# A change to a kernel

A Trainium2 kernel in raw Bass. Each change is traced through the code before it is run; then its result is given, and at the end why.

## The inputs

From the reference program:

~~~python
D_MODEL = 1024
BATCH = 1
SEQ = 256
DEPTH = 1
POOL_GROUPS = 4
POOL_WINDOWS = (2, 4, 8, 16)
POOL_GROUP_W = 128
POOL_W = POOL_GROUPS * POOL_GROUP_W
POOL_OUT_GROUP_W = D_MODEL // POOL_GROUPS
ATTN_HEADS = 16
HEAD_DIM = 64
ATTN_W = ATTN_HEADS * HEAD_DIM
Q_BLOCK = 128
N_BRANCH = 2
IN_W = POOL_W + 3 * ATTN_W + ATTN_HEADS + N_BRANCH * D_MODEL
PEER_HEADS = 8
N_KEYS = 128
N_EXPERTS = N_KEYS * N_KEYS
PEER_HALF = 128
PEER_KEY_DIM = 2 * PEER_HALF
PEER_TOPK = 16
TOK_CHUNK = 128
N_MOD = 6
EPS = 1e-6
NEG_INF = -1e30
DEPTH_2 = 2
N_A_LAYERS = DEPTH_2 // 2
N_B_LAYERS = DEPTH_2 - N_A_LAYERS
D_FF = 2816
RWKV_HEAD = 64
RWKV_HEADS = D_MODEL // RWKV_HEAD
LORA_DECAY = 64
LORA_AAA = 64
LORA_GATE = 160
RWKV_LN_EPS = 64e-5
N_SHIFT_MIX = 6
DIFF_HEAD = 64
DIFF_HEADS = D_MODEL // (2 * DIFF_HEAD)
DIFF_V_HEAD = 2 * DIFF_HEAD
NORM_EPS = 1e-6
SUBLN_EPS = 1e-5
_drawn_inputs = setup_inputs
def setup_inputs(seed=0):
    out = dict(first_inputs(seed))
    for name, value in second_inputs(seed + 1).items():
        if name != "x":
            out[name + "_2"] = value
    return out
def setup_inputs(seed=0):
    import zlib
    import numpy as np
    out = dict(_drawn_inputs(seed))
    spreads = {}
    factors = {'norm1_g': 3.675,
     'pool_scale': 4.824,
     'norm2_g': 8.656,
     'ffn_norm_2': 3.25,
     'mix_norm_2': 4.357,
     'rwkv_w1_2': 7.176,
     'rwkv_w2_2': 6.918,
     'rwkv_a0_2': 4.648,
     'rwkv_k_k_2': 64.0,
     'rwkv_k_a_2': 8.0,
     'rwkv_ln_g_2': 64.0,
     'rwkv_ln_b_2': 64.0,
     'kv_norm_2': 44.414,
     'k_norm_2': 52.389,
     'diff_q_norm_2': 64.0,
     'diff_subln_2': 64.0,
     'diff_lambda_2': 3.587}
    for name, (base, spread) in spreads.items():
        noise = np.random.default_rng([zlib.crc32(name.encode()), seed]).standard_normal(out[name].shape)
        drawn = base * np.exp(spread * noise) if base else spread * noise
        out[name] = __import__('jax').numpy.asarray(drawn.astype(out[name].dtype))
    for name, factor in factors.items():
        out[name] = (out[name] * factor).astype(out[name].dtype)
    return out
~~~

## The kernel

This version passes the check below. Parts that the changes do not touch are left out, as marked.

~~~python
import math
from contextlib import ExitStack
import concourse.bass as bass
from concourse import mybir
F32 = mybir.dt.float32
F32R = mybir.dt.float32r
U32 = mybir.dt.uint32
I32 = mybir.dt.int32
ALU = mybir.AluOpType
ACT = mybir.ActivationFunctionType
AXX = mybir.AxisListType.X
P = 128
D = 1024
T = 256
KT = D // P
TT = T // P
WRING = 3
SLOTW = 2048
CW = SLOTW // KT
# ... lines 20 to 34 left out
BASE, NSLOTS = {}, 0
for _name, _count in PHASES:
    BASE[_name] = NSLOTS
# ... lines 38 to 49 left out
        self.engine, self.done, self.count = engine, done, 0
# ... lines 51 to 56 left out
def build_program(nc, A, out):
    ctx = ExitStack()
    with ctx:
# ... lines 60 to 62 left out
        def S(name):
            if name not in sems:
                sems[name] = ctx.enter_context(nc.semaphore(name))
            return sems[name]
# ... lines 67 to 70 left out
        hf = sb("hf", [P, KT, T])
        hh = sb("hh", [P, KT, T], F32R)
        hl = sb("hl", [P, KT, T], F32R)
# ... lines 74 to 77 left out
        ident = sb("ident", [P, P])
# ... lines 79 to 89 left out
        bank = [ctx.enter_context(nc.psum_tensor(f"bank{i}", [P, 512], F32)) for i in range(8)]
# ... lines 91 to 157 left out
        def load_slot(sp, n, i, src):
            if not (isinstance(n, int) and n < WRING):
                sp.wait_ge(S("w_lo"), n - (WRING - 1))
# ... lines 161 to 185 left out
        def ffn_sp(sp, f):
            base = BASE[f"ffn{f}"]
            w_in = A["ffn_w_in_2"][f // 2, f % 2].rearrange("(k p) c -> p k c", p=P)
            w_out = A["ffn_w_out_2"][f // 2, f % 2].rearrange("(a p) d -> p a d", p=P)
# ... lines 190 to 203 left out
        def split_hi(act, n, i, loaded):
            act.wait_ge(S(f"w_loaded{i}"), loaded)
            if not (isinstance(n, int) and n < WRING):
                act.wait_ge(S("slot_done"), n - (WRING - 1))
            act.activation(w_hi[i][:, :], w_raw[i][:, :], ACT.Copy).then_inc(S("w_hi"), 1)
        def split_lo(dve, n, i):
            dve.wait_ge(S("w_hi"), n + 1)
            dve.tensor_tensor(w_lo[i][:, :], w_raw[i][:, :], w_hi[i][:, :].bitcast(F32), ALU.subtract)\
               .then_inc(S("w_lo"), 1)
        class HiStream:
            def __init__(self, act):
                self.act, self.next = act, 0
            def upto(self, n):
                while self.next <= min(n, NSLOTS - 1):
                    m = self.next
                    split_hi(self.act, m, m % WRING, 16 * (m // WRING + 1))
                    self.next += 1
        class LoStream:
            def __init__(self, dve):
                self.dve, self.next = dve, 0
            def upto(self, n):
# ... lines 225 to 231 stand in the diff
            pe.wait_ge(S("w_lo"), n + 1)
# ... lines 233 to 238 stand in the diff
                            lhs, rhs = wp[:, k, part * P:(part + 1) * P], ap[:, k, :]
                        else:
                            lhs, rhs = ap[:, k, part * P:(part + 1) * P], wp[:, k, :]
                        mm = pe.matmul(b[:, part * CW:(part + 1) * CW], lhs, rhs, start=(k == 0 and m == 0),
                                       stop=(k == KT - 1 and m == 2))
            mm.then_inc(S("slot_done"), 1)
# ... lines 245 to 248 left out
        def norm_parts(n):
            if n in (0, 2):
                parts = [[(tt, slice(0, D))] for tt in range(TT)]
            elif n in (1, 4, 8):
# ... lines 253 to 256 left out
        def norm_squares(act, n):
            seen = [0] * TT
            for ready, pieces in norm_parts(n):
                if n > 0:
                    act.wait_ge(S("x_ready"), ready)
# ... lines 262 to 266 left out
        def norm_act(act, n, hi):
            if n > 0:
                norm_squares(act, n)
            if n in SPLIT:
                for kp in range(4):
                    act.wait_ge(S("norm_hf"), 4 * n + kp + 1)
                    act.activation(hh[:, 2 * kp:2 * kp + 2, :], hf[:, 2 * kp:2 * kp + 2, :], ACT.Copy)\
                       .then_inc(S("norm_hh"), 1)
# ... lines 275 to 287 left out
        def keep_warm(pe, products, b=2):
            for _ in range(products):
                pe.matmul(bank[b][:, 0:T], ident[:, :], ones[:, :], start=True, stop=True)
        def norm_pe(pe, n):
            ready = norm_parts(n)
            if n == 0:
                pe.wait_ge(S("x_loaded"), 16)
            for kp in range(4):
                if n > 0:
                    pe.wait_ge(S("x_ready"), ready[kp][0] if len(ready[0][1]) > 1 else XREADY[n])
                for k in (2 * kp, 2 * kp + 1):
                    for tt in range(TT):
                        mm = pe.transpose(bank[4 + kp][:, (k % 2) * T + tt * P:(k % 2) * T + (tt + 1) * P],
                                          x[:, tt, k * P:(k + 1) * P], ident[:, :])
                mm.then_inc(S("norm_tr"), 1)
            pe.wait_ge(S("norm_rstd"), n + 1)
            for tt in range(TT):
                mm = pe.matmul(bank[3][:, tt * P:(tt + 1) * P], stat[:, 4 + tt:5 + tt].to_broadcast([P, P]), ident[:, :],
# ... lines 306 to 312 stand in the diff
            dve.wait_ge(S("norm_row"), n + 1)
            for kp in range(4):
                dve.wait_ge(S("norm_tr"), 4 * n + kp + 1)
                if scale is None:
                    dve.tensor_tensor(hf[:, 2 * kp:2 * kp + 2, :], bank[4 + kp][:, :].rearrange("p (a t) -> p a t", a=2),
                                      norm_row.unsqueeze(1).to_broadcast([P, 2, T]), ALU.mult)\
                       .then_inc(S("norm_scaled"), 1)
                    continue
                for k in (2 * kp, 2 * kp + 1):
                    src = bank[4 + kp][:, (k % 2) * T:(k % 2 + 1) * T]
                    v = dve.scalar_tensor_tensor(out=hf[:, k, :], in0=src, scalar=scale(k), in1=norm_row,
                                                 op0=ALU.mult, op1=ALU.mult)
                v.then_inc(S("norm_hf"), 1)
            if n > 0:
                norm_rest(dve, n)
        def norm_modulate(dve, n):
            dve.wait_ge(S("mod_dve"), MOD_DVE[f"scale{n}"])
            for kp in range(4):
# ... lines 331 to 334 left out
                v.then_inc(S("norm_hf"), 1)
        def norm_split(dve, n):
            for half in range(2):
                dve.wait_ge(S("norm_hh"), 4 * SPLIT.index(n) + 2 * half + 2)
                k0 = 4 * half
                dve.tensor_tensor(hl[:, k0:k0 + 4, :], hf[:, k0:k0 + 4, :], hh[:, k0:k0 + 4, :].bitcast(F32),
                                  ALU.subtract).then_inc(S("act_split"), 1)
        def norm_rest(dve, n):
            if n < 2:
                norm_modulate(dve, n)
            if n in SPLIT:
                norm_split(dve, n)
        SPLIT = [0, 1, 2, 4, 5, 6, 7, 8]
# ... lines 348 to 369 stand in the diff
                                           ap[:, k, :], start=(k == 0 and m == 0), stop=(k == KT - 1 and m == 2))
                mm.then_inc(S("slot_done"), 1)
            def down(n, i, r, first, last):
                pe.wait_ge(S("w_lo"), n + 1)
                pe.wait_ge(S("ffn_act"), i + (FTILES * f + 1))
                wh = w_hi[r][:, :].rearrange("p (a d) -> p a d", a=2)
                wl = w_lo[r][:, :].rearrange("p (a d) -> p a d", a=2)
                for tt in range(TT):
                    for half in range(2):
                        for a in range(2):
                            rows = slice(a * T + tt * P, a * T + (tt + 1) * P)
                            for m, (ap, wp) in enumerate(((act_hi, wh), (act_lo, wh), (act_hi, wl))):
                                mm = pe.matmul(bank[4 + 2 * tt + half][:, :], ap[:, rows],
                                               wp[:, a, half * 512:(half + 1) * 512],
                                               start=(first and a == 0 and m == 0), stop=(last and a == 1 and m == 2))
                mm.then_inc(S("slot_done"), 1)
            def step(i, first):
                n = i * 3 + (base + 2)
# ... lines 388 to 394 stand in the diff
                step(i, False)
            down(base + 32, FTILES - 1, (base + 32) % WRING, False, True)
        def ffn_act(act, f, hi):
            base = BASE[f"ffn{f}"]
            norm_act(act, {0: 2, 1: 4, 2: 6, 3: 8}[f], hi)
            hi.upto(base + 1)
            def silu(i, n):
# ... lines 402 to 404 left out
                act.activation(silu_g, bank[2][:, :], ACT.Silu).then_inc(S("ffn_silu"), 1)
            def act_round(i, n):
                act.wait_ge(S("ffn_mult"), i + (FTILES * f + 1))
                act.wait_ge(S("slot_done"), n)
                act.activation(act_hi[:, :], act_f, ACT.Copy).then_inc(S("ffn_act_hi"), 1)
# ... lines 410 to 431 left out
        def ffn_dve(dve, f, lo):
# ... lines 433 to 436 left out
            def mult(i, n):
                dve.wait_ge(S("ffn_silu"), i + (FTILES * f + 1))
# ... lines 439 to 468 left out
            for tt in range(TT):
                for half in range(2):
                    part = x[:, tt, half * 512:(half + 1) * 512]
# ... lines 472 to 548 left out
        def setup_pe(pe):
            pe.wait_ge(S("consts"), CONSTS["ident"])
            pe.wait_ge(S("c_loaded"), 16)
            pe.transpose(bank[4][:, 0:KT], c_rows, ident[0:KT, 0:KT]).then_inc(S("setup_tr"), 1)
# ... lines 553 to 605 left out
            return o
        WIN = BASE["w_in"]
# ... lines 608 to 617 stand in the diff
                    mod_turn_pe(pe, (n - 1) // 8)
                if n == WIN + 1:
                    for k in range(KT):
                        mm = pe.matmul(bank[2][0:HEADS, 0:T], w_f[:, k, :], hf[:, k, :], start=(k == 0),
# ... lines 622 to 625 left out
            for g in range(4):
                for half in range(2):
                    mm = pe.matmul(bank[4 + g][:, half * T:(half + 1) * T], w_pool[:, g, half * P:(half + 1) * P],
# ... lines 629 to 632 left out
            for b in range(2):
                pe.wait_ge(S(f"proj_free{b}"), projection_number(U0) // 2)
# ... lines 635 to 656 left out
            def values(h):
                po = DH * (h % 2)
                pe.wait_ge(S("att_pT"), h + 1)
                if h % 2 == 0 and h >= 4:
                    pe.wait_ge(S("att_out"), h // 2 - 1)
# ... lines 662 to 666 left out
            for h in range(HEADS + 4):
                if h < HEADS:
                    scores(h)
                if h < 3:
                    keep_warm(pe, 3, 7)
                if 3 <= h <= HEADS + 2:
# ... lines 673 to 682 stand in the diff
            o = Order(act, S("act_order"))
            act.wait_ge(S("forget_z"), 1)
# ... lines 685 to 690 left out
            act.activation(mask_r, amask[:, :], ACT.Copy).then_inc(S("att_consts"), 1)
            act.wait_ge(S("consts"), CONSTS["ident"])
            act.activation(ident_r, ident[:, :], ACT.Copy).then_inc(S("att_consts"), 1)
            act.wait_ge(S("cumf"), 2)
            act.activation(negf_hi, negf, ACT.Copy).then_inc(S("att_consts"), 1)
        def block1_gate_out(act, n):
            j = n - WIN
            if Q0 <= n < K0:
                b, free = evac_ready(act, n)
                act.activation(qT[:, 2 * j:2 * j + 2, :], b[:, :], ACT.Copy, scale=DH ** -0.5).then_inc(free, 1)
# ... lines 701 to 706 left out
        def block1_act(act, hi):
# ... lines 708 to 712 left out
            for n in range(WIN, WIN + 22):
                hi.upto(n + 2)
                if n == WIN + 3:
                    forget_softplus(act)
                block1_gate_out(act, n)
            def exps(h):
# ... lines 719 to 721 left out
                for qt in range(TT):
                    keys = slice(P * qt, P * qt + P * (qt + 1))
# ... lines 724 to 726 left out
            def copy_out(h):
                act.wait_ge(S("att_turned"), h + 1)
# ... lines 729 to 742 stand in the diff
        def forget_sums(dve, o):
            dve.wait_ge(S("forget_logits"), 1)
# ... lines 745 to 748 left out
            o(dve.tensor_tensor(logf, logf, ftmp, ALU.subtract))
# ... lines 750 to 754 left out
            dve.tensor_tensor(negf_lo, negf, negf_hi.bitcast(F32), ALU.subtract).then_inc(S("att_consts"), 1)
# ... lines 756 to 777 left out
        def block1_dve(dve, lo, o):
# ... lines 779 to 811 left out
            def gate(k):
                dve.wait_ge(S("att_pv"), 2 * k + 2)
                dve.tensor_tensor(hf[:, k, :], bank[6 + k % 2][:, 0:T], gb[:, k, :], ALU.mult).then_inc(S("att_gated"), 1)
                dve.wait_ge(S("att_gated"), k + 1)
                dve.tensor_tensor(hf[:, k, :], hf[:, k, :], ga[:, k, :], ALU.add).then_inc(S("att_out"), 1)
            for h in range(HEADS + 6):
                if h < HEADS:
                    row_max(h)
                if 1 <= h <= HEADS:
# ... lines 821 to 829 stand in the diff
            src = upool
            for b, free in ((projection_number(U0) % 2, projection_number(U0) // 2 + 1),
                            (projection_number(U0 + 1) % 2, projection_number(U0 + 1) // 2 + 1)):
# ... lines 833 to 840 left out
            for g, w in enumerate(POOL_WINDOWS):
                s = win[:, g % 2, g, :]
                dve.scalar_tensor_tensor(out=pooled[:, g, 16:T], in0=s[:, 16:T], scalar=1.0 / w, in1=upool[:, g, 16:T],
                                         op0=ALU.mult, op1=ALU.subtract)
                o(dve.tensor_tensor(s[:, 0:16], s[:, 0:16], inv_count[:, g, :], ALU.mult))
            o.wait()
            for g in range(4):
# ... lines 848 to 853 stand in the diff
                lo.upto(base + j + 2)
                b, free = evac_ready(dve, base + j)
                two = b[:, :].rearrange("p (a t) -> p a t", a=TT)
                part = x[:, :, j * CW:(j + 1) * CW]
                if gate_bc is not None:
                    dve.tensor_tensor(tmp[:, j % 2], two, gate_bc[:, j * CW:(j + 1) * CW].unsqueeze(1)
                                      .to_broadcast([P, TT, CW]), ALU.mult).then_inc(free, 1)
                    dve.wait_ge(free, projection_number(base + j) // 2 + 1)
                    dve.tensor_tensor(part, part, tmp[:, j % 2], ALU.add).then_inc(S("x_ready"), 1)
                else:
                    dve.tensor_tensor(part, part, two, ALU.add).then_inc(free, 1)
                    dve.wait_ge(free, projection_number(base + j) // 2 + 1)
                    dve.sem_inc(S("x_ready"), 1)
        QRY = BASE["query"]
# ... lines 868 to 899 left out
        def unit_columns(u):
            return slice(u * TOPK, (u + 1) * TOPK)
        EARLY_HEADS = 4
        V0_DONE = P + LAG
        def keys_pe(pe):
            pe.wait_ge(S("keys"), 16)
            for g in range(4):
                for j in range(4):
                    mm = pe.transpose(bank[4 + g][:, j * P:(j + 1) * P], keys_rows[:, 4 * g + j, :], ident[:, :])
                mm.then_inc(S("keys_tr"), 1)
# ... lines 910 to 924 stand in the diff
                    pe.wait_ge(S("key_scores_read"), h - 1)
                for tt in range(TT):
                    for i in range(2):
                        c = (tt * 2 + i) * P
                        mm = pe.matmul(bank[2 + h % 2][:, c:c + P], query[:, h % 2, i, tt * P:(tt + 1) * P],
# ... lines 930 to 936 stand in the diff
            for i in range(STEPS):
                unit, at = divmod(i, TOPK)
                if at == 4 and unit < PEER_HEADS - EARLY_HEADS:
                    project(pe, QRY + unit + EARLY_HEADS, hh, hl, "F")
                if at == 9 and unit <= PEER_HEADS - EARLY_HEADS:
                    key_scores(unit + EARLY_HEADS - 1)
                if i >= LAG:
# ... lines 944 to 947 left out
                    for half in range(2):
                        mm = pe.matmul(bank[4 + 2 * tt + half][:, :], diag[:, turn % RROWS, :],
                                       ring_rows[turn % RROWS][:, half * 512:(half + 1) * 512],
                                       start=(r % P == 0), stop=True, skip_group_check=True)
                    mm.then_inc(S(f"row_used{turn % RROWS}"), 1)
        def keys_act(act):
            for g in range(4):
                act.wait_ge(S("keys_tr"), g + 1)
                act.activation(keysT[:, 4 * g:4 * g + 4, :], bank[4 + g][:, :], ACT.Copy).then_inc(S("keysT"), 1)
        def peer_act(act, hi):
            norm_act(act, 1, hi)
            for tt in range(TT):
                for half in range(2):
                    act.wait_ge(S("h2tok_tr"), 2 * tt + half + 1)
                    act.activation(h2tok[:, tt, half * 512:(half + 1) * 512], bank[4 + 2 * tt + half][:, :], ACT.Copy)\
                       .then_inc(S("h2tok"), 1)
            def query_out(h):
# ... lines 965 to 967 left out
                act.activation(query[:, h % 2], b[:, :], ACT.Copy).then_inc(S("query"), 1)
# ... lines 969 to 1044 left out
        def top16(dve, o, values, tops, indices):
            n = range(len(values))
            for b in range(2):
                part = slice(8 * b, 8 * b + 8)
# ... lines 1049 to 1100 left out
        def peer_dve(dve, lo, o):
# ... lines 1102 to 1117 left out
            def add_experts(tt):
                row_consumed(dve, v_turn(tt * P + P - 1))
                for half in range(2):
                    part = slice(half * 512, (half + 1) * 512)
# ... lines 1122 to 1156 left out
        RKV = BASE["rkv"]
        dx, gate_fm = fm(bigs(0)), fm(bigs(0))
        mixed = [fm(bigs(1)), fm(bigs(2))]
        rT, kkT, keyT, vrw, sig, aT = fm(bigs(3)), fm(bigs(1)), fm(bigs(4)), tm(bigs(5)), fm(bigs(6)), fm(bigs(7))
        scratch, kk_squares, growth = fm(bigs(2)), fm(aux[:, 0:SLOTW]), fm(aux[:, 2 * SLOTW:3 * SLOTW])
# ... lines 1162 to 1228 left out
        def head_sums_pe(pe, i, squares):
            pe.wait_ge(S("head_squares"), 4 * (i + 1))
            for k in range(KT):
                half, i = k // 4, k % 4
# ... lines 1233 to 1251 left out
        def head_scale_dve(dve, i, values, gain):
            for kp in range(4):
                dve.wait_ge(S("head_spread"), 4 * i + kp + 1)
                part = values[:, 2 * kp:2 * kp + 2, :]
                dve.scalar_tensor_tensor(out=part, in0=part, scalar=gain, in1=bank[4 + kp][:, :]
                                         .rearrange("p (a t) -> p a t", a=2), op0=ALU.mult, op1=ALU.mult)\
# ... lines 1258 to 1274 stand in the diff
                                   start=(k == 0), stop=(k == KT - 1))
            mm.then_inc(S("lora_mid"), 1)
            for m in range(3):
                pe.wait_ge(S("lora_act"), m + 1)
                for kp in range(4):
# ... lines 1280 to 1282 left out
                    for k in (2 * kp, 2 * kp + 1):
                        o_ = bank[4 + q % 2][:, (k % 2) * T:(k % 2 + 1) * T]
                        cols = slice(k * P, (k + 1) * P)
# ... lines 1286 to 1291 left out
            pe.wait_ge(S("act_split"), SPLITS["mix_k"])
            for n in range(RKV + 4, RKV + 8):
                project(pe, n, hh, hl, "F")
            pe.wait_ge(S("act_split"), SPLITS["mix_v"])
# ... lines 1296 to 1319 left out
            for b in range(2):
                pe.wait_ge(S(f"proj_free{b}"), (projection_number(RKV + 12) + 1 - b) // 2)
# ... lines 1322 to 1326 left out
            keep_warm(pe, 26)
            pe.wait_ge(S("mix_normed"), 1)
            pe.wait_ge(S("bonus_v"), 1)
            for kp in range(4):
                for b, src in ((4 + kp, y_tok), (kp, bigs(5))):
                    for k in (2 * kp, 2 * kp + 1):
                        for tt in range(TT):
# ... lines 1334 to 1344 stand in the diff
            xin, u = vecs[g]
            if st > 0 or pr > 0:
# ... lines 1347 to 1351 left out
            tok = slice(tt * P, (tt + 1) * P)
            for i in range(4):
                h, k = 8 * qq + 2 * i + g, 4 * qq + i
                ch = slice(g * DH, (g + 1) * DH)
# ... lines 1356 to 1425 left out
        def wkv_dve(dve):
# ... lines 1427 to 1430 left out
            for pr, (tt, qq) in enumerate(PAIRS):
                for st in range(STAGES):
                    for g in range(2):
# ... lines 1434 to 1458 left out
                        elif st == 6:
                            dve.tensor_copy(mDt, b[1])
                            v = dve.tensor_tensor(heads(mK), heads(b[3]), each(up_incl), ALU.mult)
                        elif st == 7:
                            dve.tensor_tensor(heads(mD2t), heads(b[3]), each(up_incl), ALU.mult)
                            v = dve.tensor_tensor(u, u, b[1][:, 0:T], ALU.add)
                        elif st in (8, 9):
# ... lines 1466 to 1470 left out
                        v.then_inc(S("wkv_dve"), 1)
# ... lines 1472 to 1481 stand in the diff
                act.activation(rT[:, 2 * j:2 * j + 2, :], b[:, :], ACT.Copy).then_inc(free, 1)
# ... lines 1483 to 1485 left out
            act.activation(mid_a, bank[3][LORA:2 * LORA, 0:T], ACT.Copy).then_inc(S("lora_act"), 1)
            mix_hi(1, 5)
# ... lines 1488 to 1490 left out
            for q in range(12):
# ... lines 1492 to 1498 stand in the diff
                        a = act.activation(gate_fm[:, k, :], src, ACT.Copy)
# ... lines 1500 to 1502 left out
                if q == 3:
                    hi.upto(RKV + 6)
            act.wait_ge(S("act_split"), SPLITS["mix_k"])
            for j in range(4):
                hi.upto(RKV + 4 + j + 2)
                b, free = evac_ready(act, RKV + 4 + j)
                act.activation(keyT[:, 2 * j:2 * j + 2, :], b[:, :], ACT.Copy)
                for k in (2 * j, 2 * j + 1):
                    src = b[:, (k % 2) * T:(k % 2 + 1) * T]
                    act.activation(kkT[:, k, :], src, ACT.Copy, scale=col("k_k", k))
# ... lines 1513 to 1519 left out
            act.wait_ge(S("act_split"), SPLITS["mix_v"])
# ... lines 1521 to 1525 left out
            act.activation(growth, hf[:, :, :], ACT.Exp, scale=DECAY).then_inc(S("decays"), 1)
            act.wait_ge(S("decays"), 1)
            act.activation(carry, carry, ACT.Exp, scale=-DECAY)
            act.activation(hf[:, :, :], hf[:, :, :], ACT.Exp, scale=-DECAY).then_inc(S("decays"), 1)
# ... lines 1530 to 1534 left out
            for j in range(4):
                act.wait_ge(S("bk_turned"), j + 1)
                act.activation(tok_bk[:, j * 512:(j + 1) * 512], bank[4 + j][:, :], ACT.Copy).then_inc(S("bk_tok"), 1)
# ... lines 1538 to 1543 left out
            for kp in range(4):
                act.wait_ge(S("mix_turned"), kp + 1)
                for k in (2 * kp, 2 * kp + 1):
# ... lines 1547 to 1554 stand in the diff
            dve.wait_ge(S("norm_hf"), 16)
            o(dve.tensor_scalar(dx[:, :, 0:1], hf[:, :, 0:1], -1.0, None, ALU.mult))
            o(dve.tensor_tensor(dx[:, :, 1:T], hf[:, :, 0:T - 1], hf[:, :, 1:T], ALU.subtract))
            o.wait()
            def mix(position, m):
# ... lines 1560 to 1572 stand in the diff
            mix(3, 4)
            dve.tensor_scalar(one_minus_ka, vec[:, COL["k_a"]:COL["k_a"] + KT], -1.0, 1.0, ALU.mult, ALU.add)\
               .then_inc(S("one_minus_ka"), 1)
            lo.upto(RKV + 5)
# ... lines 1577 to 1580 left out
            rest(1, 5)
            dve.wait_ge(S("lora_mid"), 3)
# ... lines 1583 to 1589 stand in the diff
                                         ALU.mult, ALU.add))
            lo.upto(RKV + 6)
# ... lines 1592 to 1595 left out
            o(dve.tensor_tensor(tiles, tiles, tile_mid.unsqueeze(2).to_broadcast([P, KT * TT, P]), ALU.subtract))
            o.wait()
            lo.upto(RKV + 7)
            o(dve.tensor_tensor(sig_flat, sums, sig_flat, ALU.subtract))
# ... lines 1600 to 1634 left out
            dve.tensor_tensor(rT, rT, hf[:, :, :], ALU.mult).then_inc(S("wkv_in"), 1)
# ... lines 1636 to 1662 left out
            for kp in range(4):
                dve.wait_ge(S("y_affine"), kp + 1)
                part = scratch[:, 2 * kp:2 * kp + 2, :]
# ... lines 1666 to 1673 stand in the diff
        KV, DQ = BASE["kv"], BASE["diff_q"]
        k_sh, v_sh, q_df = fm(bigs(0)), tm(bigs(1)), fm(bigs(2))
        k_squares, q_squares = fm(bigs(2)), fm(bigs(3))
        def head_out(act, n, values, squares, j):
            b, free = evac_ready(act, n)
            act.activation(values[:, 2 * j:2 * j + 2, :], b[:, :], ACT.Copy)
            act.activation(squares[:, 2 * j:2 * j + 2, :], b[:, :], ACT.Square).then_inc(S("head_squares"), 1)
            act.wait_ge(S("head_squares"), (4 if values is k_sh else 8) + j + 1)
# ... lines 1682 to 1690 stand in the diff
                    head_spread_pe(pe, 1)
            pe.wait_ge(S("head_normed"), 8)
        def kv_act(act, hi):
            norm_act(act, 5, hi)
            for j in range(8):
                hi.upto(KV + j + 2)
                if j < 4:
                    head_out(act, KV + j, k_sh, k_squares, j)
# ... lines 1699 to 1726 left out
        def key_span(qt):
            return slice(P * qt, P * qt + P * (qt + 1))
# ... lines 1729 to 1738 left out
                    .then_inc(S("distances"), 1)
        def diff_pool(pool):
# ... lines 1741 to 1749 stand in the diff
            head_spread_pe(pe, 2)
            pe.wait_ge(S("lam_read"), 1)
            pe.wait_ge(S("head_normed"), 12)
            def scores(h):
                for c in range(2):
                    if h >= 1:
                        pe.wait_ge(S("df_masked"), 2 * h - 1 + c)
                    ch = slice(DH * c, DH * (c + 1))
# ... lines 1758 to 1769 left out
            def values(h):
# ... lines 1771 to 1777 left out
            for h in range(DIFF_HEADS + 3):
# ... lines 1779 to 1782 left out
                if h >= 3:
                    values(h - 3)
            pe.wait_ge(S("mix_normed"), 2)
            for kp in range(4):
                for k in (2 * kp, 2 * kp + 1):
                    for tt in range(TT):
# ... lines 1789 to 1797 stand in the diff
            norm_act(act, 7, hi)
            act.wait_ge(S("lam_sums"), 1)
            act.activation(lam_exp, lam_exp, ACT.Exp).then_inc(S("lam_exp"), 1)
            for j in range(4):
                hi.upto(DQ + j + 2)
                head_out(act, DQ + j, q_df, q_squares, j)
            head_root_act(act, 2)
            hi.upto(DQ + 6)
# ... lines 1806 to 1813 left out
            def copy_out(h):
# ... lines 1815 to 1817 left out
                act.activation(df_pT[:, h % 2, :], bank[4 + h % 2][:, 0:384], ACT.Copy).then_inc(S("df_pT"), 1)
# ... lines 1819 to 1837 left out
            for kp in range(4):
                act.wait_ge(S("mix_scaled"), kp + 5)
                act.activation(hh[:, 2 * kp:2 * kp + 2, :], hf[:, 2 * kp:2 * kp + 2, :], ACT.Copy).then_inc(S("mix_out_hi"), 1)
            hi.upto(BASE["diff_o"] + 5)
        def diff_dve(dve, lo, o):
# ... lines 1843 to 1850 left out
            dve.scalar_tensor_tensor(out=lam_row, in0=lam_exp[:, 1:2], scalar=-LAM_INIT, in1=lam_exp[:, 0:1],
                                     op0=ALU.add, op1=ALU.subtract).then_inc(S("lam_row"), 1)
# ... lines 1853 to 1902 left out
            for kp in range(4):
# ... lines 1904 to 1912 stand in the diff
        def _(sp):
            for name, count in PHASES:
                if name.startswith("ffn"):
                    ffn_sp(sp, int(name[3]))
                elif name == "w_in":
                    front_sp(sp)
                else:
                    for n in range(BASE[name], BASE[name] + count):
                        load_slot(sp, n, n % WRING, slot_source(n))
# ... lines 1922 to 1996 left out
~~~

## The check

Each version is built for the chip and then run in the instruction-level simulator with its race detector on. The run must end, and the outputs must be finite and agree with the reference within bounds. A version can fail by a data race, a semaphore race, a deadlock, NaN or inf, wrong values, a read of memory that it has not written, or a refusal by the build. The simulator fills memory that was never written with NaN and refuses most reads of bytes that still belong to an earlier tile.

## Change 1, to the kernel above

~~~diff
--- before.py
+++ after.py
@@ -225,7 +225,22 @@
                 while self.next <= min(n, NSLOTS - 1):
                     split_lo(self.dve, self.next, self.next % WRING)
                     self.next += 1
-        def project(pe, n, hi, lo, mode):
+        def fresh(pe, hi_name, hi_before, hi_step, split):
+            def hi_ready(k):
+                if k % hi_step == 0:
+                    pe.wait_ge(S(hi_name), hi_before + k // hi_step + 1)
+            def lo_ready(k):
+                if k % 4 == 0:
+                    pe.wait_ge(S("act_split"), SPLITS[split] - 1 + k // 4)
+            return hi_ready, lo_ready
+        def fresh_norm(pe, n):
+            return fresh(pe, "norm_hh", 4 * SPLIT.index(n), 2, f"norm{n}")
+        def fresh_product(pe, out, wide, k, term, w_pair, a_pair):
+            first, last = k == 0 and term == 0, k == KT - 1 and term == 2
+            w, a = ((w_pair[0], a_pair[0]), (w_pair[1], a_pair[0]), (w_pair[0], a_pair[1]))[term]
+            lhs, rhs = (a, w) if wide else (w, a)
+            return pe.matmul(out, lhs, rhs, start=first, stop=last)
+        def project(pe, n, hi, lo, mode, ready=None):
             number = projection_number(n)
             b = bank[number % 2]
             wh, wl = slot_view(w_hi[n % WRING]), slot_view(w_lo[n % WRING])
@@ -233,6 +248,20 @@
             if number >= 2:
                 pe.wait_ge(S(f"proj_free{number % 2}"), number // 2)
             for part in range(2):
+                if part == 0 and ready:
+                    hi_ready, lo_ready = ready
+                    for term in range(3):
+                        for k in range(KT):
+                            if term == 0:
+                                hi_ready(k)
+                            elif term == 2:
+                                lo_ready(k)
+                            if mode == "F":
+                                pair = (wh[:, k, 0:P], wl[:, k, 0:P]), (hi[:, k, :], lo[:, k, :])
+                            else:
+                                pair = (wh[:, k, :], wl[:, k, :]), (hi[:, k, 0:P], lo[:, k, 0:P])
+                            fresh_product(pe, b[:, 0:CW], mode == "T", k, term, *pair)
+                    continue
                 for k in range(KT):
                     for m, (wp, ap) in enumerate(((wh, hi), (wh, lo), (wl, hi))):
                         if mode == "F":
@@ -306,7 +335,7 @@
                                start=True, stop=True)
             mm.then_inc(S("norm_spread"), 1)
             if n > 0:
-                keep_warm(pe, 14)
+                keep_warm(pe, 14 if n == 3 else 4)
         def norm_dve(dve, n, scale):
             dve.wait_ge(S("norm_spread"), n + 1)
             dve.tensor_copy(norm_row, bank[3][:, 0:T]).then_inc(S("norm_row"), 1)
@@ -348,22 +377,32 @@
         XREADY = {1: 4, 2: 6, 3: 10, 4: 14, 5: 18, 6: 18, 7: 22, 8: 26}
         SPLITS = {}
         _total = 0
-        for _step, _n in [("norm0", 2), ("y1", 1), ("norm1", 2), ("norm2", 2), ("mix_r", 1), ("mix_k", 1),
-                          ("mix_v", 1), ("rwkv_y", 1), ("norm4", 2), ("norm5", 2), ("norm6", 2), ("norm7", 2),
-                          ("diff_y", 1), ("norm8", 2)]:
+        for _step, _n in [("norm0", 2), ("y1", 2), ("norm1", 2), ("norm2", 2), ("mix_r", 2), ("mix_k", 1),
+                          ("mix_v", 1), ("rwkv_y", 2), ("norm4", 2), ("norm5", 2), ("norm6", 2), ("norm7", 2),
+                          ("diff_y", 2), ("norm8", 2)]:
             _total += _n
             SPLITS[_step] = _total
         def ffn_pe(pe, f):
             base = BASE[f"ffn{f}"]
             norm = {0: 2, 1: 4, 2: 6, 3: 8}[f]
             norm_pe(pe, norm)
-            pe.wait_ge(S("act_split"), SPLITS[f"norm{norm}"])
-            def up(n, i, r, b, freed):
+            def up(n, i, r, b, freed, ready=None):
                 pe.wait_ge(S("w_lo"), n + 1)
                 if not (isinstance(i, int) and i + f == 0):
                     pe.wait_ge(S(freed), i + FTILES * f)
                 wh, wl = slot_view(w_hi[r]), slot_view(w_lo[r])
                 for part in range(2):
+                    if part == 0 and ready:
+                        hi_ready, lo_ready = ready
+                        for term in range(3):
+                            for k in range(KT):
+                                if term == 0:
+                                    hi_ready(k)
+                                elif term == 2:
+                                    lo_ready(k)
+                                fresh_product(pe, b[:, 0:T], False, k, term, (wh[:, k, 0:P], wl[:, k, 0:P]),
+                                              (hh[:, k, :], hl[:, k, :]))
+                        continue
                     for k in range(KT):
                         for m, (wp, ap) in enumerate(((wh, hh), (wh, hl), (wl, hh))):
                             mm = pe.matmul(b[:, part * T:(part + 1) * T], wp[:, k, part * P:(part + 1) * P],
@@ -388,7 +427,7 @@
                 up(n, i + 1, (base + 2) % WRING, bank[2], "ffn_silu")
                 up(n + 1, i + 1, (base + 3) % WRING, bank[3], "ffn_mult")
                 down(n + 2, i, (base + 4) % WRING, first, False)
-            up(base, 0, base % WRING, bank[2], "ffn_silu")
+            up(base, 0, base % WRING, bank[2], "ffn_silu", fresh_norm(pe, norm))
             up(base + 1, 0, (base + 1) % WRING, bank[3], "ffn_mult")
             step(0, True)
             with pe.Fori(1, FTILES - 1) as i:
@@ -608,10 +647,9 @@
         Q0, K0, V0, U0, GA0, GB0 = WIN, WIN + 4, WIN + 8, WIN + 12, WIN + 14, WIN + 18
         def block1_pe(pe):
             pe.wait_ge(S("mod_dve"), MOD_DVE["sh1_sc1"])
-            keep_warm(pe, 10)
-            pe.wait_ge(S("act_split"), SPLITS["norm0"])
+            keep_warm(pe, 3)
             for n in range(WIN, WIN + 22):
-                project(pe, n, hh, hl, "T" if V0 <= n < U0 else "F")
+                project(pe, n, hh, hl, "T" if V0 <= n < U0 else "F", fresh_norm(pe, 0) if n == WIN else None)
                 if MOD_FRONT + n < MOD_SLOTS:
                     mod_pe(pe, MOD_FRONT + n)
                 if n in (9, 17):
@@ -673,10 +711,9 @@
                     turn(h - 3)
                 if h >= 4:
                     values(h - 4)
-            keep_warm(pe, 13)
-            pe.wait_ge(S("act_split"), SPLITS["y1"])
+            keep_warm(pe, 2)
             for n in range(BASE["w_out"], BASE["w_out"] + 4):
-                project(pe, n, hh, hl, "T")
+                project(pe, n, hh, hl, "T", fresh(pe, "y1_hi", 0, 2, "y1") if n == BASE["w_out"] else None)
                 if n == BASE["w_out"] + 1:
                     keys_pe(pe)
         def forget_softplus(act):
@@ -729,14 +766,19 @@
                 if h >= 2:
                     act.wait_ge(S("att_pv"), h - 1)
                 act.activation(att_pT[:, h % 2, :], bank[4 + h % 2][:, 0:384], ACT.Copy).then_inc(S("att_pT"), 1)
+            def y1_hi(kp):
+                act.wait_ge(S("att_out"), 2 * kp + 2)
+                act.activation(hh[:, 2 * kp:2 * kp + 2, :], hf[:, 2 * kp:2 * kp + 2, :], ACT.Copy).then_inc(S("y1_hi"), 1)
             for h in range(HEADS + 3):
                 if h < HEADS:
                     exps(h)
                 if h >= 3:
                     copy_out(h - 3)
+                if h in (12, 16, 18):
+                    y1_hi((h - 12) // 3)
             act.wait_ge(S("att_out"), HEADS // 2)
             act.dma_start(keys_rows, A["peer_sub_keys"][0].rearrange("h i n c -> n (h i) c")).then_inc(S("keys"), 16)
-            act.activation(hh[:, :, :], hf[:, :, :], ACT.Copy).then_inc(S("y1_hi"), 1)
+            y1_hi(3)
             hi.upto(BASE["w_out"] + 4)
             keys_act(act)
             hi.upto(BASE["w_out"] + 5)
@@ -821,9 +863,7 @@
                     normalise(h - 1)
                 if h >= 7 and h % 2 == 1:
                     gate((h - 7) // 2)
-            dve.wait_ge(S("y1_hi"), 1)
-            dve.tensor_tensor(hl[:, :, :], hf[:, :, :], hh[:, :, :].bitcast(F32), ALU.subtract)\
-               .then_inc(S("act_split"), 1)
+            split_rest(dve, hf, "y1_hi", 0)
             residual(dve, lo, BASE["w_out"], gt1)
         def pool_windows(dve, o):
             win = big[:, 7 * SLOTW:8 * SLOTW].rearrange("p (b g t) -> p b g t", b=2, g=4)
@@ -848,6 +888,12 @@
                 dve.tensor_tensor(pooled[:, g, 0:16], win[:, g % 2, g, 0:16], upool[:, g, 0:16], ALU.subtract)\
                    .then_inc(S("pooled"), 1)
         res_count = [0]
+        def split_rest(dve, values, hi_name, hi_before):
+            for half in range(2):
+                k = slice(4 * half, 4 * half + 4)
+                dve.wait_ge(S(hi_name), hi_before + 2 * half + 2)
+                dve.tensor_tensor(hl[:, k, :], values[:, k, :], hh[:, k, :].bitcast(F32), ALU.subtract)\
+                   .then_inc(S("act_split"), 1)
         def residual(dve, lo, base, gate_bc=None):
             tmp = big[:, 0:2 * 512].rearrange("p (b a c) -> p b a c", b=2, a=TT)
             for j in range(4):
@@ -910,15 +956,15 @@
         def peer_pe(pe):
             pe.wait_ge(S("keysT"), 4)
             norm_pe(pe, 1)
-            pe.wait_ge(S("norm_hf"), 8)
-            for tt in range(TT):
-                for half in range(2):
-                    for j in range(4):
-                        k = 4 * half + j
-                        mm = pe.transpose(bank[4 + 2 * tt + half][:, j * P:(j + 1) * P],
-                                          hf[:, k, tt * P:(tt + 1) * P], ident[:, :])
-                    mm.then_inc(S("h2tok_tr"), 1)
-            pe.wait_ge(S("act_split"), SPLITS["norm1"])
+            def turn_h2():
+                pe.wait_ge(S("norm_hf"), 8)
+                for tt in range(TT):
+                    for half in range(2):
+                        for j in range(4):
+                            k = 4 * half + j
+                            mm = pe.transpose(bank[4 + 2 * tt + half][:, j * P:(j + 1) * P],
+                                              hf[:, k, tt * P:(tt + 1) * P], ident[:, :])
+                        mm.then_inc(S("h2tok_tr"), 1)
             def key_scores(h):
                 pe.wait_ge(S("query"), h + 1)
                 if h >= 2:
@@ -930,7 +976,9 @@
                                        keysT[:, 2 * h + i, :], start=True, stop=True)
                 mm.then_inc(S("key_scores"), 1)
             for h in range(EARLY_HEADS):
-                project(pe, QRY + h, hh, hl, "F")
+                project(pe, QRY + h, hh, hl, "F", fresh_norm(pe, 1) if h == 0 else None)
+                if h == 0:
+                    turn_h2()
                 if h >= 1:
                     key_scores(h - 1)
             pe.wait_ge(S("h2tok"), 4)
@@ -1258,17 +1306,16 @@
                    .then_inc(S("head_normed"), 1)
         def rwkv_pe(pe):
             norm_pe(pe, 3)
-            keep_warm(pe, 16)
-            pe.wait_ge(S("act_split"), SPLITS["mix_r"])
+            keep_warm(pe, 6)
             for n in range(RKV, RKV + 4):
-                project(pe, n, hh, hl, "F")
+                project(pe, n, hh, hl, "F", fresh(pe, "mix_hi", 0, 2, "mix_r") if n == RKV else None)
             pe.wait_ge(S("lora_w"), 16 * 7)
             for m, (w, o_) in enumerate(((lw1, bank[2][0:LORA, 0:T]), (la1, bank[3][LORA:2 * LORA, 0:T]))):
-                pe.wait_ge(S("mixed"), 2 + m)
+                pe.wait_ge(S("mixed"), 1 + m)
                 for k in range(KT):
                     mm = pe.matmul(o_, w[:, k, :], mixed[(1 + m) % 2][:, k, :], start=(k == 0), stop=(k == KT - 1))
                 mm.then_inc(S("lora_mid"), 1)
-            pe.wait_ge(S("mixed"), 4)
+            pe.wait_ge(S("mixed"), 3)
             for b, c0, c1 in ((6, 0, P), (7, P, LORA_G)):
                 for k in range(KT):
                     mm = pe.matmul(bank[b][0:c1 - c0, 0:T], lg1[:, k, c0:c1], mixed[1][:, k, :],
@@ -1334,11 +1381,8 @@
                             mm = pe.transpose(bank[b][:, (k % 2) * T + tt * P:(k % 2) * T + (tt + 1) * P],
                                               src[:, tt * D + k * P:tt * D + (k + 1) * P], ident[:, :])
                 mm.then_inc(S("mix_turned"), 1)
-            pe.wait_ge(S("mix_scaled"), 4)
-            keep_warm(pe, 8)
-            pe.wait_ge(S("act_split"), SPLITS["rwkv_y"])
             for n in range(BASE["rwkv_o"], BASE["rwkv_o"] + 4):
-                project(pe, n, hh, hl, "T")
+                project(pe, n, hh, hl, "T", fresh(pe, "mix_out_hi", 0, 2, "rwkv_y") if n == BASE["rwkv_o"] else None)
         def wkv_stage(pe, pr, tt, qq, st, g):
             b = bank[4 * g:4 * g + 4]
             mD, mDt, mD2, mD2t, mT, mE, mK = mats[g]
@@ -1472,10 +1516,13 @@
         def rwkv_act(act, hi):
             norm_act(act, 3, hi)
             def mix_hi(i, position):
-                act.wait_ge(S("mixed"), position)
+                act.wait_ge(S("mixed"), position - 1)
                 act.wait_ge(S("slot_done"), RKV + 4 * i)
                 act.activation(hh[:, :, :], mixed[(position - 1) % 2], ACT.Copy).then_inc(S("mix_hi"), 1)
-            mix_hi(0, 1)
+            for kp in range(4):
+                act.wait_ge(S("mixed_r"), kp + 1)
+                act.activation(hh[:, 2 * kp:2 * kp + 2, :], mixed[0][:, 2 * kp:2 * kp + 2, :], ACT.Copy)\
+                   .then_inc(S("mix_hi"), 1)
             for j in range(4):
                 hi.upto(RKV + j + 2)
                 b, free = evac_ready(act, RKV + j)
@@ -1492,7 +1539,7 @@
                 m, kp = q // 4, q % 4
                 act.wait_ge(S("lora_out"), q + 1)
                 if q == 8:
-                    act.wait_ge(S("mixed"), 6)
+                    act.wait_ge(S("mixed"), 5)
                 for k in (2 * kp, 2 * kp + 1):
                     src = bank[4 + q % 2][:, (k % 2) * T:(k % 2 + 1) * T]
                     if m == 2:
@@ -1547,8 +1594,10 @@
                     a = act.activation(scratch[:, k, :], bank[4 + kp][:, (k % 2) * T:(k % 2 + 1) * T], ACT.Identity,
                                        scale=col("ln_g", k), bias=col("ln_b", k))
                 a.then_inc(S("y_affine"), 1)
-            act.wait_ge(S("mix_scaled"), 4)
-            act.activation(hh[:, :, :], scratch, ACT.Copy).then_inc(S("mix_out_hi"), 1)
+            for kp in range(4):
+                act.wait_ge(S("mix_scaled"), kp + 1)
+                act.activation(hh[:, 2 * kp:2 * kp + 2, :], scratch[:, 2 * kp:2 * kp + 2, :], ACT.Copy)\
+                   .then_inc(S("mix_out_hi"), 1)
             hi.upto(BASE["rwkv_o"] + 5)
         def rwkv_dve(dve, lo, o):
             norm_dve(dve, 3, lambda k: col("mix0", k))
@@ -1560,13 +1609,16 @@
                 for k in range(KT):
                     v = dve.scalar_tensor_tensor(out=mixed[(position - 1) % 2][:, k, :], in0=dx[:, k, :],
                                                  scalar=col(f"mu{m}", k), in1=hf[:, k, :], op0=ALU.mult, op1=ALU.add)
-                v.then_inc(S("mixed"), 1)
+                    if position == 1 and k % 2:
+                        v.then_inc(S("mixed_r"), 1)
+                if position > 1:
+                    v.then_inc(S("mixed"), 1)
             def rest(i, position):
-                dve.wait_ge(S("mix_hi"), i + 1)
+                dve.wait_ge(S("mix_hi"), i + 4)
                 dve.tensor_tensor(hl[:, :, :], mixed[(position - 1) % 2], hh[:, :, :].bitcast(F32), ALU.subtract)\
                    .then_inc(S("act_split"), 1)
             mix(1, 0)
-            rest(0, 1)
+            split_rest(dve, mixed[0], "mix_hi", 0)
             mix(2, 3)
             lo.upto(RKV + 2)
             dve.wait_ge(S("act_split"), SPLITS["mix_r"])
@@ -1583,7 +1635,7 @@
             mix(6, 2)
             sums = hf[:, :, :].rearrange(flat)
             sig_flat = bigs(6)
-            dve.wait_ge(S("mixed"), 6)
+            dve.wait_ge(S("mixed"), 5)
             dve.wait_ge(S("lora_out_read"), 4)
             for j in range(KT * TT):
                 o(dve.tensor_tensor_scan(sums[:, j * P:(j + 1) * P], ones[:, 0:P], sig_flat[:, j * P:(j + 1) * P], 0.0,
@@ -1666,8 +1718,7 @@
                 o(dve.tensor_tensor(part, part, bank[kp][:, :].rearrange("p (a t) -> p a t", a=2), ALU.add))
                 o.wait()
                 dve.tensor_tensor(part, part, gate_fm[:, 2 * kp:2 * kp + 2, :], ALU.mult).then_inc(S("mix_scaled"), 1)
-            dve.wait_ge(S("mix_out_hi"), 1)
-            dve.tensor_tensor(hl[:, :, :], scratch, hh[:, :, :].bitcast(F32), ALU.subtract).then_inc(S("act_split"), 1)
+            split_rest(dve, scratch, "mix_out_hi", 0)
             residual(dve, lo, BASE["rwkv_o"])
         def rwkv_pool(pool):
             norm_pool(pool, 3)
@@ -1682,9 +1733,8 @@
             act.sem_inc(free, 1)
         def kv_pe(pe):
             norm_pe(pe, 5)
-            pe.wait_ge(S("act_split"), SPLITS["norm5"])
             for j in range(8):
-                project(pe, KV + j, hh, hl, "F" if j < 4 else "T")
+                project(pe, KV + j, hh, hl, "F" if j < 4 else "T", fresh_norm(pe, 5) if j == 0 else None)
                 if j == 4:
                     head_sums_pe(pe, 1, k_squares)
                 if j == 5:
@@ -1741,9 +1791,8 @@
             norm_pool(pool, 7)
         def diff_pe(pe):
             norm_pe(pe, 7)
-            pe.wait_ge(S("act_split"), SPLITS["norm7"])
             for n in range(DQ, DQ + 4):
-                project(pe, n, hh, hl, "F")
+                project(pe, n, hh, hl, "F", fresh_norm(pe, 7) if n == DQ else None)
             pe.wait_ge(S("lam_row"), 1)
             pe.matmul(bank[2][:, 0:1], ones[0:1, 0:P], lam_row, start=True, stop=True).then_inc(S("lam_column"), 1)
             head_sums_pe(pe, 2, q_squares)
@@ -1789,9 +1838,8 @@
                         mm = pe.transpose(bank[4 + kp][:, (k % 2) * T + tt * P:(k % 2) * T + (tt + 1) * P],
                                           o_tok[:, tt, k * P:(k + 1) * P], ident[:, :])
                 mm.then_inc(S("mix_turned"), 1)
-            pe.wait_ge(S("act_split"), SPLITS["diff_y"])
             for n in range(BASE["diff_o"], BASE["diff_o"] + 4):
-                project(pe, n, hh, hl, "T")
+                project(pe, n, hh, hl, "T", fresh(pe, "mix_out_hi", 4, 2, "diff_y") if n == BASE["diff_o"] else None)
         def diff_act(act, hi):
             act.wait_ge(S("x_ready"), XREADY[4])
             act.dma_start(lam_rows, A["diff_lambda_2"].rearrange("o (a b) c -> o a b c", a=2)).then_inc(S("lam_loaded"), 16)
@@ -1904,9 +1952,7 @@
                 dve.wait_ge(S("mix_turned"), kp + 5)
                 dve.tensor_scalar(hf[:, 2 * kp:2 * kp + 2, :], bank[4 + kp][:, :].rearrange("p (a t) -> p a t", a=2),
                                   subln_gain, None, ALU.mult).then_inc(S("mix_scaled"), 1)
-            dve.wait_ge(S("mix_out_hi"), 5)
-            dve.tensor_tensor(hl[:, :, :], hf[:, :, :], hh[:, :, :].bitcast(F32), ALU.subtract)\
-               .then_inc(S("act_split"), 1)
+            split_rest(dve, hf, "mix_out_hi", 4)
             residual(dve, lo, BASE["diff_o"])
         block = ctx.enter_context(nc.Block())
         @block.sync
~~~

### Trace

1. Hunks in order.
- Adds `fresh`, `fresh_norm`, `fresh_product`; `project` takes `ready`, and part 0 then runs term by term into `b[:, 0:CW]`.
- `norm_pe`: keep_warm 14 becomes 4 except at n==3 (bank 2).
- SPLITS: y1, mix_r, rwkv_y, diff_y go from 1 to 2. `up` takes `ready`; ffn loses its act_split wait.
- block1_pe: same for norm0 and y1. Act: `y1_hi` in four pieces (at h 12, 16, 18 and the end). DVE: `split_rest` in two halves.
- peer_pe: `turn_h2` moves behind project(QRY).
- rwkv: `mixed_r` is new, `mixed` counts drop by one, `mix_hi` gains 3, `mix_out_hi` becomes 4 pieces, and a mix_scaled wait goes.
- kv and diff: act_split waits go; diff's mix_out_hi offset is 4.

2. `fresh_product` arithmetic. The terms are (w_hi,a_hi), (w_lo,a_hi), (w_hi,a_lo), the same three products as the old loop. `start` is set at k=0, term 0; `stop` at k=7, term 2. Mode T gives lhs `hi[:, k, 0:P]`, rhs `wh[:, k, :]`, output 256 columns; mode F gives lhs `wh[:, k, 0:P]`, rhs `hi[:, k, :]`. Both match the old part 0. Does part 1's start destroy part 0? The Trainium skill's PSUM page says first_mm clears bits, not data, and part 0 is finished by then. Columns 0..255 keep their sums.

3. Wait values for norms. `norm_act` increments norm_hh four times per norm in SPLIT. For norm 4 the index is 3: waits 13, 14, 15, 16 at k=0, 2, 4, 6, each covering chunks k and k+1. `lo_ready` waits SPLITS-1 at k=0 and SPLITS at k=4; `norm_split` increments once per half. Part 1 follows after all of them. The totals run norm0 2, y1 4, norm1 6, norm2 8, mix_r 10, mix_k 11, mix_v 12, rwkv_y 14, norm4 16, and `split_rest` supplies two wherever a 1 became 2. norm 3 is not in SPLIT and gets no `fresh_norm`.

4. What did the removed act_split waits also order? For block 1, `w_f` reads hf at WIN+1, after the PE waited norm_hh 4, which act reached only after norm_hf 4. For ffn, `up` goes to bank 2 and bank 3; bank 3 was read by `dve.tensor_copy(norm_row, bank[3]...)`, ahead of the hf writes on DVE. Banks 4 to 7 are read before the norm_hf increments, so `down` is covered too.

5. y1 on act. `y1_hi(0)` at h=12 waits att_out 2. Does this starve exps(13)? att_out 2 is gate(1), at DVE h=9: scores(9), exps(8), att_pv 4. values(3) needs att_pT 4, from copy_out(3) at act h=6. All precede. `y1_hi((16-12)//3 = 1)` waits att_out 4: gate(3) at DVE h=13, which needs normalise(12) and att_pv 8; values(7) runs at PE h=11. `y1_hi(2)` at h=18 waits att_out 6: gate(5) at DVE h=17, with all 16 exps and copy_out(15) already issued. No cycle.

6. hh is now overwritten during attention. Could the last w_in project still read it? att_out comes from att_pv, incremented by PE matmuls issued after those projects; the skill's TensorE page says matmuls complete in program order. Whether left-out lines borrow hh as attention scratch is not visible.

7. w_out's first product may start with only y1_hi 1. Are old score banks still being read? The PE has already passed values(15), whose wait `att_pT >= 16` follows copy_out(15), the turn of head 15 and its softmax. The printed chain puts the score readers earlier.

8. Peer. act's h2tok copies now wait for project(QRY). That needs w_lo QRY+1. `residual` runs `lo.upto(base + j + 2)`, reaching w_out+5, and act has done `hi.upto(BASE["w_out"] + 5)`. If query follows w_out (PHASES is left out, though w_out+4 fits), slot QRY is split before the norm. proj_free is raised by DVE in residual. Nothing project(QRY) needs waits on h2tok. `turn_h2` still waits norm_hf 8 before reusing banks 4 to 7.

9. rwkv counts. Position 1 increments mixed_r at k=1, 3, 5, 7 and never mixed; position p leaves mixed at p-1. lora waits 1 and 2 are positions 2 and 3; 3 is position 4; act and DVE waits of 5 are position 6; `mix_hi(1, 5)` waits 4. mix_hi is 4 after position 1, so `rest(1, 5)` waits 5, correct. Position 3 reuses mixed[0] after DVE's wait on SPLITS["mix_r"], itself behind mix_hi 4.

10. The old `mix_hi(0, 1)` also waited slot_done >= RKV, and the new loop does not. Can act overwrite hh while ffn products read it? mixed_r follows DVE's norm_spread 4 and norm_tr waits, incremented by PE instructions behind every earlier ffn matmul. The ordering remains.

11. rwkv_o is the sharpest place. `mix_turned` fills banks 0 to 7, and DVE reads `bank[kp]` for kp 0..3. The old PE waited mix_scaled 4; now project starts at mix_out_hi 1, meaning mix_scaled 1. If its bank were 1, it would collide with DVE's kp=1 read. The number must exclude ffn slots, since ffn never raises proj_free. Counting from 0 (`if number >= 2`): w_in 22, w_out 4, query 8, rkv 12 make 46, even, so bank 0. DVE read bank 0 before its kp=0 increment. The next project uses bank 1, after mix_out_hi 4 and thus mix_scaled 4. `projection_number` itself is left out, but the printed counts agree.

12. scratch pieces: act copies chunk kp after mix_scaled kp+1, while DVE writes other chunks. diff: rwkv leaves mix_out_hi at 4, so fresh waits 5..8 and split_rest 6 and 8; act's mix_scaled waits kp+5 still fit. Its turns use banks 4 to 7, clear of bank 0.

13. kv and diff_q use mode F for their first project, and `norm_pe` changes only its repeat count. Any hidden wait on mixed or mix_hi cannot be checked.

14. Forecast: no fault found. The riskiest access is rwkv_o's early write to bank 0 beside DVE's reads of banks 1 to 3. `act.wait_ge(S("mix_scaled"), kp + 1)` ahead of mix_out_hi, with an even project number, closes it. A pass is expected; the remaining doubt lies in left-out lines.

Verdict before the run: it passes the check (chance of passing: 83 in 100).

### Result

The version passed the check. It also gave the right result on a Trainium2 chip.

## Why change 1 passed

A near version failed with a data race:

~~~text
PsumBankConflict: PSUM bank conflict (core 0): DVE READ(bank2) and the earlier PE WRITE(bank2) both use PSUM bank 2, partitions 0-31, and nothing orders them: the earlier instruction is PE instruction #5614 and engine DVE is only synchronized with PE instructions through #5599.
Prior Instruction I-13479 :  PE Matmult out=[dt.float32@bank2_set:[[512, 128], [1, 256]]] in=[dt.float32@ones_set:[[256, 128], [1, 256]], dt.float32@ident_set:[[128, 128], [1, 128]]] start_tensor_calc=True stop_tensor_calc=True tile_size=(128, 128) tile_position=(0, 0) 
[cut]
~~~

From that version to this one:

~~~diff
--- before.py
+++ after.py
@@ -1382,5 +1382,4 @@
                                               src[:, tt * D + k * P:tt * D + (k + 1) * P], ident[:, :])
                 mm.then_inc(S("mix_turned"), 1)
-            keep_warm(pe, 7)
             for n in range(BASE["rwkv_o"], BASE["rwkv_o"] + 4):
                 project(pe, n, hh, hl, "T", fresh(pe, "mix_out_hi", 0, 2, "rwkv_y") if n == BASE["rwkv_o"] else None)
~~~

The tightest place is the start of `rwkv_o`. The turns fill all eight banks (`(4 + kp, y_tok), (kp, bigs(5))`), and DVE then adds `bank[kp]` for kp 0 to 3. The change deletes PE's `pe.wait_ge(S("mix_scaled"), 4)` together with `keep_warm(pe, 8)`.

In the near version `keep_warm(pe, 7)` stands right after the turns with no wait. Its default is `b=2`, so `bank[b][:, 0:T]` is written while DVE's kp=2 read may still be due. The message names that pair: a PE write of 256 columns of bank2 from `ones` and `ident`, and a DVE read of bank2. DVE was synchronized through #5599. The kp=3 turn adds 8 transposes and the warm-ups 7; 15 reaches #5614, so the pair is likely the last warm-up against the kp=2 read.

With those products gone, PE's next write is the first `project`. `hi_ready(0)` waits `mix_out_hi` 1, which act raises after `mix_scaled` 1, after DVE read bank 0. Counting 22 + 4 + 8 + 12 = 46 projections gives bank 0; `projection_number` itself is left out. The next project, on bank 1, comes after `mix_out_hi` 4. The ordering comes from the code; that an unordered same-bank pair fails comes from the message.

The trace in hindsight. The forecast was right. Step 11 decided it: it found the deleted wait, the DVE reads of banks 0 to 3 and the even projection number. Step 11 did not mention that a warm-up left in that place would write bank 2, which is what the near version's run shows. Its bank 0 rests on the left-out `projection_number` and on ffn not raising `proj_free`. Steps 6, 7 and 8 also rest on left-out lines (scratch use of hh, the score banks, `PHASES`). The run met no fault at those places, and the chip run gave the right result; a bank 1 start was not run.

To carry over. When a wait on PE is removed so a product can start early, check every PE write that now follows it, warm-up products into a default PSUM bank included, against the DVE reads of that bank the wait had covered.
